# A change to a kernel

A Trainium2 kernel in raw Bass. Each change is traced through the code before it is run; then its result is given, and at the end why.

## The inputs

From the reference program:

~~~python
D_MODEL = 1024
BATCH = 1
SEQ = 256
DEPTH = 1
HEAD_DIM = 64
N_HEADS = 4
BRANCH_W = N_HEADS * HEAD_DIM
N_BRANCH = 4
Q_BLOCK = 128
CMP_BLOCK = 32
SEL_BLOCK = 64
SEL_TOPK = 16
NSA_WINDOW = 512
SWA_WINDOW = 128
SWA_KV_HEADS = 2
RET_CHUNK = 128
RMS_EPS = 1e-6
LN_EPS = 1e-5
NEG_INF = -1e30
TINY = 1e-30
FORCED_SCORE = 1e4
IN_WIDTHS = (
    BRANCH_W, 6 * HEAD_DIM, 3 * N_HEADS, BRANCH_W,
    BRANCH_W, SWA_KV_HEADS * HEAD_DIM, SWA_KV_HEADS * HEAD_DIM, BRANCH_W,
    BRANCH_W, BRANCH_W, BRANCH_W, BRANCH_W,
    BRANCH_W, BRANCH_W, BRANCH_W, BRANCH_W,
)
IN_W = sum(IN_WIDTHS)
IN_OFFSETS = tuple(int(v) for v in np.cumsum(IN_WIDTHS)[:-1])
DEPTH_2 = 2
N_A_LAYERS = DEPTH_2 // 2
N_B_LAYERS = DEPTH_2 - N_A_LAYERS
CONV_WIDTH = 31
DIFF_HEADS = 8
DIFF_HEAD_DIM = 64
DIFF_V_DIM = 2 * DIFF_HEAD_DIM
ROT_DIM = DIFF_HEAD_DIM // 4
ROPE_THETA = 500000.0
MEM_TOKENS = 256
MEM_HEADS = 4
MEM_HEAD_DIM = D_MODEL // MEM_HEADS
SUBLN_EPS = 1e-5
def setup_inputs(seed=0):
    out = dict(first_inputs(seed))
    for name, value in second_inputs(seed + 1).items():
        if name != "x":
            out[name + "_2"] = value
    return out
def setup_inputs(seed=0):
    import zlib
    import numpy as np
    out = dict(_drawn_inputs(seed))
    spreads = {}
    factors = {'b_ada': 3.063,
     'norm_g': 3.098,
     'cmp_pos': 8.0,
     'sink': 8.0,
     'norm_mix_2': 3.468,
     'norm_mem_2': 8.0,
     'norm_ffn_2': 3.117,
     'norm_final_2': 2.963,
     'conv_b_pw1_2': 5.93,
     'conv_ln_g_2': 2.907,
     'conv_ln_b_2': 5.5,
     'conv_b_pw2_2': 3.209,
     'kv_norm_2': 4.857,
     'diff_lambda_k1_2': 4.685,
     'diff_lambda_k2_2': 5.248,
     'diff_subln_g_2': 6.195}
    for name, (base, spread) in spreads.items():
        noise = np.random.default_rng([zlib.crc32(name.encode()), seed]).standard_normal(out[name].shape)
        drawn = base * np.exp(spread * noise) if base else spread * noise
        out[name] = jnp.asarray(drawn.astype(out[name].dtype))
    for name, factor in factors.items():
        out[name] = (out[name] * factor).astype(out[name].dtype)
    return out
~~~

## The kernel

This version passes the check below. Parts that the changes do not touch are left out, as marked.

~~~python
from contextlib import ExitStack
import numpy as np
import concourse.bass as bass
from concourse import mybir
F32 = mybir.dt.float32
F32R = mybir.dt.float32r
I32 = mybir.dt.int32
ALU = mybir.AluOpType
ACT = mybir.ActivationFunctionType
AX = mybir.AxisListType
P = 128
D = 1024
S = 256
NT = S // P
KT = D // P
HD = 64
NH = 4
BW = NH * HD
CMP = 32
NC = S // CMP
TAPS = 31
DH = 8
ROT = 16
MH = 4
# ... lines 25 to 27 left out
CK, CN = 4, 512
RMS_EPS, LN_EPS = 1e-6, 1e-5
NEG = -1e30
# ... lines 31 to 36 stand in the diff
W_D_Q, W_D_K, W_D_V, W_D_Z = 2700, 2956, 3212, 3468
COMMON = {"ident": (0, 128), "ones": (128, 128), "causal": (256, 256), "invfreq": (512, 8), "half": (520, 8)}
COMMON_W = 528
FIRST = {"alibi": (0, 1024), "window": (1024, 1024), "decay": (2048, 1024), "strict": (3072, 384),
         "after": (3456, 128), "cmp_bias": (3584, 64), "cmp_mask": (3648, 64), "block": (3712, 256)}
FIRST_W = 3968
def constants():
# ... lines 44 to 46 left out
    common = np.zeros((P, COMMON_W), np.float32)
# ... lines 48 to 52 left out
    first = np.zeros((P, FIRST_W), np.float32)
    k, i = np.arange(P)[:, None], np.arange(2 * P)[None, :]
    gamma = 1.0 - 2.0 ** (-5.0 - np.arange(NH))
    for h in range(NH):
        bias = -slopes[h] * rel
# ... lines 58 to 67 left out
    rows = np.arange(NH * NC)[:, None] // NC
# ... lines 69 to 73 left out
class Lane:
    def __init__(self, eng, sem):
        self.eng, self.sem, self.count, self.met, self.last = eng, sem, 0, {}, None
    def wait(self, *marks):
        for m in marks:
            if m is not None and self.met.get(m.sem.name, 0) < m.value:
                self.eng.wait_ge(m.sem, m.value)
                self.met[m.sem.name] = m.value
    def after(self, *marks):
        self.wait(self.last, *marks)
        return self.eng
    def beside(self, *marks):
        self.wait(*marks)
        return self.eng
    def done(self, instruction):
        instruction.then_inc(self.sem, 1)
        self.count += 1
        self.last = Mark(self.sem, self.count)
        return self.last
class Slot:
    def __init__(self, t):
        self.t, self.marks, self.busy = t, (), False
# ... lines 96 to 100 left out
        self.marks, self.busy = marks, False
class Ring:
    def __init__(self, tensors):
        self.slots, self.at = [Slot(t) for t in tensors], 0
    def take(self):
        self.at += 1
        slot = self.slots[(self.at - 1) % len(self.slots)]
        assert not slot.busy
        slot.busy = True
        return slot
class Loads:
    def __init__(self, lane, sem):
        self.lane, self.sem, self.sent, self.own = lane, sem, {}, {}
    def start(self, name, dst, src, *marks):
        if name not in self.own:
            self.own[name], self.sent[name] = self.sem("load_" + name), 0
        self.lane.wait(*marks)
        self.lane.eng.dma_start(dst, src).then_inc(self.own[name], 16)
        self.sent[name] += 16
        return Mark(self.own[name], self.sent[name])
class Weights:
    N_RAW, N_SPLIT = 4, 3
    def __init__(self, k, plan):
# ... lines 124 to 126 left out
        self.low = [k.sb(f"w_low{i}", [P, CK * CN], F32R) for i in range(self.N_SPLIT)]
        self.read = [None] * self.N_SPLIT
# ... lines 129 to 136 stand in the diff
        pieces, nk = self.plan[i]
        w = sum(n for _, n in pieces)
# ... lines 139 to 142 left out
        slot, at = self.raw[i % self.N_RAW], 0
# ... lines 144 to 150 left out
        k, slot, j = self.k, self.raw[i % self.N_RAW], i % self.N_SPLIT
# ... lines 152 to 155 left out
        slot.free = (v,)
        self.load(i + self.N_RAW)
    def take(self):
        if self.due is not None:
            self.split(self.due)
        i = self.used
        self.used += 1
        return self.view(self.high[i % self.N_SPLIT], i), self.view(self.low[i % self.N_SPLIT], i), self.ready[i]
# ... lines 164 to 171 left out
        self.ready, self.free = [ready] * n, [()] * n
class Norm:
    def __init__(self, k, name, layer, slot=0):
        self.k, self.gain, self.slot = k, k.load_gain(name, layer, slot), slot
        self.sums = k.stat(2 * NT)
        self.seen, self.squares = [0] * NT, {}
        self.roots = k.stat(NT)
    def take(self, n, t, mark, squares=True):
        k, at = self.k, slice(n * CN, (n + 1) * CN)
        x, hn = k.X[:, t, at], k.HN[:, t, at]
# ... lines 182 to 190 left out
    def turn(self, n, mark):
        k = self.k
        for t in range(NT):
            k.transposed(k.HN[:, t, :], [n * CN + P * i for i in range(CK)], k.H, n * CK, t, mark)
        k.hn_free = (k.pe.last,)
# ... lines 196 to 200 left out
        self.mark = p.done(p.after().tensor_tensor(self.roots, mean, k.half[:, 0:NT], ALU.pow))
    def root(self, t):
        for l in (self.k.act, self.k.vec):
            l.wait(self.mark)
        return self.roots[:, t:t + 1]
class Kernel:
    def __init__(self, nc, ctx, w):
# ... lines 208 to 210 left out
        self.pe, self.vec = lane("pe_done", nc.tensor), lane("vec_done", nc.vector)
        self.act, self.pool = lane("act_done", nc.scalar), lane("pool_done", nc.gpsimd)
        self.stream = Loads(lane("sp_done", nc.sync), self.sem)
        self.side = Loads(self.pool, self.sem)
# ... lines 215 to 217 left out
        self.small = Ring([bank(f"small{i}") for i in range(4)])
        self.stats = self.sb("stats", [P, 768])
        self.stat_at = 0
        self.late = []
    def sem(self, name):
        return self.ctx.enter_context(self.nc.semaphore(name))
    def sb(self, name, shape, dt=F32):
        return self.phase.enter_context(self.nc.sbuf_tensor(name, shape, dt))
    def stat(self, n):
        self.stat_at += n
        assert self.stat_at <= 768, self.stat_at
        return self.stats[:, self.stat_at - n:self.stat_at]
    def pair(self, name, tiles, n=S):
        return tuple(self.sb(f"{name}_{part}", [P, tiles, n], F32R)[:, :, :] for part in ("high", "low"))
    def load_gain(self, name, layer, slot=0):
        v = self.w[name] if layer is None else self.w[name][layer]
        return self.row(f"gain{slot}", self.G[slot].t[:, :], v, self.vec.last)
    def ring(self, name, n, shape):
        return Ring([self.sb(f"{name}{i}", shape) for i in range(n)])
# ... lines 237 to 243 stand in the diff
    def block(self, x, tiles, items, evacuate, order=None):
        pe = self.pe
        banks = [self.product.take() for _ in range(1 + max(i[0] for i in items))]
# ... lines 247 to 252 left out
        for first, part, complete in order:
            high, low, ready = self.weights.take()
            pe.wait(ready, *x.ready[first // CK])
# ... lines 256 to 274 left out
    def flush(self):
        late, self.late = self.late, []
        for f in late:
            f()
    def columns(self, x, tiles, evacuate, w=CN):
        def both(banks, m):
# ... lines 281 to 294 stand in the diff
        return self.vec.done(self.vec.beside(mark, a).tensor_tensor(low, src, high.bitcast(F32), ALU.subtract))
    def transposed(self, src, cols, x, tile0, t, mark, scale=None):
        for g in range(0, len(cols), 4):
            part = cols[g:g + 4]
            bank = self.small.take()
            self.pe.wait(mark, *bank.free)
# ... lines 301 to 308 left out
            self.vec.wait(*x.free[chunk])
# ... lines 310 to 317 left out
    def row(self, name, dst, vector, *marks):
        return self.side.start(name, dst, vector.rearrange("(a n) -> a n", a=1).broadcast_to((P, vector.shape[0])), *marks)
    def inverse_root(self, sums, width, eps, mark, scale=1.0):
        n = sums.shape[1]
        mean, root = self.stat(n), self.stat(n)
        p = self.pool
        m = p.done(p.after(mark).tensor_scalar(mean, sums, 1.0 / width, eps, ALU.mult, ALU.add))
        m = p.done(p.after(m).tensor_tensor(root, mean, self.half[:, 0:n], ALU.pow))
        if scale != 1.0:
            m = p.done(p.after(m).tensor_scalar(root, root, scale, None, ALU.mult))
        return root, m
    def normed(self, x_marks, gain, gain_mark, out, shift=None):
        marks = []
# ... lines 331 to 339 left out
    def norm_operand(self, x_marks, gain, gain_mark, x, shift=None):
        self.act.wait(*self.hn_free)
        marks = self.normed(x_marks, gain, gain_mark, self.HN, shift)
        for t in range(NT):
            self.transposed(self.HN[:, t, :], [P * i for i in range(KT)], x, 0, t, marks[t])
        self.hn_free = (self.pe.last,)
    def add_to_x(self, n, t, bank, m):
        V, x = self.vec, self.X[:, t, n * CN:(n + 1) * CN]
        v = V.done(V.beside(m).tensor_tensor(x, x, bank.t[:, :], ALU.add))
        bank.free = (v,)
# ... lines 350 to 354 left out
    def copy_to(self, dst_of, func=ACT.Copy, scale_of=None):
        def evacuate(t, bank, m):
            dst = dst_of(t)
            scale = 1.0 if scale_of is None else scale_of(t)
            a = self.act.done(self.act.beside(m).activation(dst, bank.t[:, 0:dst.shape[-1]], func, scale=scale))
            bank.free = (a,)
            self.copied = a
        return evacuate
    def run(self, tasks, fill=(), limit=3):
# ... lines 364 to 373 left out
        for _ in fill:
            pass
    def softmax_rows(self, bank, m, nh, nk, bias, scale, floor=None):
        V, A = self.vec, self.act
        slot = self.rows_ring.take()
# ... lines 379 to 381 left out
        bank.free = (v,)
        top, neg, sums = self.stat(nh), self.stat(nh), self.stat(nh)
# ... lines 384 to 391 left out
    def turn(self, pieces, mark, done_with):
        bank, slot = self.small.take(), self.turned.take()
        self.pe.wait(mark, *bank.free)
        for i, p in enumerate(pieces):
            tr = self.nc.tensor.transpose(bank.t[:, i * P:(i + 1) * P], p, self.ident)
        m = self.pe.done(tr)
        done_with.free = (m,)
        n = P * len(pieces)
# ... lines 400 to 405 stand in the diff
        k.phase = phase
# ... lines 407 to 444 stand in the diff
            return v.rearrange("p (a b) -> p a b", a=dims[0]) if dims else v
# ... lines 446 to 458 stand in the diff
        q_c, k_c = k.sb("q_c", [HD, NH, S]), k.sb("k_c", [HD, NH, S])
        q_d, k_d = k.sb("q_d", [HD, NH, S]), k.sb("k_d", [HD, NH, S])
# ... lines 461 to 469 left out
        merged = k.sb("merged", [P, NT, D])
        sig = Ring([k.HN[:, i, :].rearrange("p (t n) -> p t n", t=NT) for i in range(NT)])
        A.wait(*k.hn_free)
        y_ring = k.ring("y", 2, two)
        y_op = [Operand(*k.pair(f"y_op{i}", BW // P)) for i in range(2)]
        made = {}
# ... lines 476 to 480 left out
            def evacuate(banks, m):
                for i in range(4):
                    a = heads(banks[i // 2], S * (i % 2), (q, kk)[i // 2], 2 * (i % 2), m)
                    banks[i // 2].free = (a,)
                made[name] = a
# ... lines 486 to 488 left out
            def evacuate(t, bank, m):
                A.done(A.beside(m).activation(vt[:, t, :], bank.t[:, 0:w_v], ACT.Copy))
                a = A.done(A.beside(m).activation(zt[:, t, :], bank.t[:, w_v:w_v + w_z], ACT.Silu))
                bank.free = (a,)
                made[name] = a
            return evacuate
        def block_c3():
            inner = vz_block(v_b, z["b"], "b_v")
            def evacuate(banks, m):
                made["b_k"] = heads(banks[0], 0, k_b, 0, m)
                banks[0].free = (made["b_k"],)
                for t in range(NT):
                    inner(t, banks[1 + t], m)
            return k.block(k.H, KT, [(0, 0, None, 0, P)] + [(1 + t, 0, t, P, 384) for t in range(NT)], evacuate)
        def block_c2():
            def evacuate(banks, m):
                for i in range(2):
                    a = heads(banks[0], S * i, q_b, 2 * i, m)
                banks[0].free = (a,)
                for t in range(NT):
                    a = A.done(A.beside(m).activation(z["a"][:, t, :], banks[1 + t].t[:, 0:BW], ACT.Silu))
                    banks[1 + t].free = (a,)
                made["b_q"] = a
            return k.block(k.H, KT, [(0, S * i, None, BW + P * i, P) for i in range(2)]
                           + [(1 + t, 0, t, 0, BW) for t in range(NT)], evacuate)
        def block_c1():
            def evacuate(banks, m):
# ... lines 516 to 525 left out
            items = [(0, 0, None, 0, P), (0, S, None, P, P)]
# ... lines 527 to 529 left out
        def block_c0():
            def evacuate(banks, m):
                for i in range(2):
                    a = heads(banks[0], S * i, q_a, 2 * i, m)
                banks[0].free = (a,)
                a = A.done(A.beside(m).activation(cmp_t[:, :], banks[1].t[:, 0:S], ACT.Copy))
# ... lines 536 to 561 stand in the diff
        def finish(branch, y, mark, op):
            V.wait(made[{"a": "b_q", "b": "b_v", "c": "c_v", "d": "d_v"}[branch]])
            for t in range(NT):
                v = V.done(V.after(mark).tensor_tensor(y.t[:, t, :], y.t[:, t, :], z[branch][:, t, :], ALU.mult))
            def turn():
                for t in range(NT):
                    k.transposed(y.t[:, t, :], [0, P], op, 0, t, v)
                y.free = (k.pe.last,)
# ... lines 570 to 576 left out
        def mix_keys(slot, mark, v, h, y):
            bank = k.small.take()
            k.pe.wait(mark, *bank.free)
# ... lines 580 to 596 left out
        def retention_norm(y):
# ... lines 598 to 601 left out
            sq = slot.t[:, :].rearrange("p (g d) -> p g d", d=HD)
# ... lines 603 to 612 left out
        def stick(h, y):
# ... lines 614 to 616 left out
            zt, sp, strict = slot.t[:, 0:n], soft.t[:, 0:n], table("strict")
# ... lines 618 to 620 left out
            A.done(A.after().activation(sp, sp, ACT.Exp, scale=-1.0))
            a = A.done(A.after().activation(sp, sp, ACT.Ln, bias=1.0))
# ... lines 623 to 628 stand in the diff
            after, ones = table("after"), k.ones
            T.matmul(bank.t[:, 0:S], after, sp[:, 0:S], start=True, stop=True, skip_group_check=True)
# ... lines 631 to 690 left out
        sink = k.sb("sink_row", [P, NH])
        V.wait(k.row("sink", sink[:, :], w["sink"][0]))
        def compressed(y):
            bank = k.small.take()
            k.pe.wait(l3, *bank.free)
# ... lines 696 to 703 left out
            for j in range(2):
                bank = k.small.take()
                r = slice(j * HD, (j + 1) * HD)
                k.pe.wait(v, l1, *bank.free)
# ... lines 708 to 717 left out
            k.pe.wait(a, v, l2, *b0.free, *b1.free)
# ... lines 719 to 743 left out
            v = V.done(V.after(m, *slot.free).scalar_tensor_tensor(s, bank.t[:, 0:n], HD ** -0.5, table("cmp_bias"), ALU.mult, ALU.add))
# ... lines 745 to 748 left out
            V.done(V.after(a).tensor_tensor(s, s, table("cmp_mask"), ALU.mult))
# ... lines 750 to 775 left out
        def chain(*gens):
            for g in gens:
                yield from g
        def all_of(gen):
            for _ in gen:
                pass
# ... lines 782 to 807 stand in the diff
        k.run([softmax_group(q_a, lambda h: kk[:, :], lambda h, j: vv[:, j, :], "alibi", hs, t, made["a_q"], Out(y.t, first, gi))
               for kk, vv, gi, first in ((k_sel, v_sel, 1, True),) for hs, t in groups]
# ... lines 810 to 833 stand in the diff
        p.done(p.after().tensor_scalar(means[:, 0:NT], means[:, 0:NT], 1.0 / D, RMS_EPS, ALU.mult, ALU.add))
# ... lines 835 to 843 left out
ORDER = (3, 2, 1, 0)
def drain(gen):
    for _ in gen:
        pass
# ... lines 848 to 859 left out
def memory_attention(k, layer, keys, values, made):
    V, A, T = k.vec, k.act, k.nc.tensor
# ... lines 862 to 873 left out
    drain(q_block(0))
    scale = (D // MH) ** -0.5
# ... lines 876 to 879 left out
    def head(h):
        bank, slot = k.small.take(), k.rows_ring.take()
        k.pe.wait(made["q", h // 2], made["keys", layer], *bank.free)
# ... lines 883 to 890 left out
        top, neg, sums, inv = k.stat(NT), k.stat(NT), k.stat(NT), k.stat(NT)
# ... lines 892 to 897 left out
        bank.free = (a,)
# ... lines 899 to 903 left out
        bank = k.small.take()
        k.pe.wait(tm, made["values", layer], *bank.free)
# ... lines 906 to 911 left out
        turned.free = (m,)
        at = slice(h * MHT, (h + 1) * MHT)
        v = k.split_operand(bank.t[:, :].rearrange("p (k n) -> p k n", n=S), m, o.high[:, at, :], o.low[:, at, :])
        bank.free = (v,)
        o.ready[h // 2] = (v,)
        made["attended"] = k.so_far()
    def fill():
        yield from q_block(1)
        yield
# ... lines 921 to 927 stand in the diff
        norm = k.next_norm
        hidden = Operand(*k.pair(f"hidden{layer}", FT))
        mids = k.ring(f"mid{layer}_", 2, [P, NT, CN])
        def up_to(slot, n):
            def evacuate(t, bank, m):
                w = slot.w
                v = V.done(V.beside(m, slot.gated).scalar_tensor_tensor(slot.t[:, t, 0:w], bank.t[:, slot.at:slot.at + w], norm.root(t),
                                                                        slot.t[:, t, 0:w], ALU.mult, ALU.mult))
                bank.free = (v,)
                def turn():
                    k.transposed(slot.t[:, t, :], [P * i for i in range(w // P)], hidden, n * (CN // P), t, v)
                    slot.free = (k.pe.last,)
                k.late.append(turn)
            return evacuate
        full = FF // CN
        for n in range(full):
            slot = mids.take()
            slot.w, slot.at = CN, 0
            def gate_to(t, bank, m):
                A.wait(*slot.free)
                k.copy_to(lambda t: slot.t[:, t, :], ACT.Silu, norm.root)(t, bank, m)
# ... lines 949 to 954 stand in the diff
            A.wait(*slot.free)
# ... lines 956 to 958 left out
        drain(k.columns(k.H, KT, last))
        k.next_norm = following()
        for n in range(D // CN):
            drain(k.columns(hidden, FT, k.add_block(n)))
# ... lines 963 to 966 left out
def conv_layer(k, w, mem, kv, made):
    V, A, T = k.vec, k.act, k.nc.tensor
    with ExitStack() as phase:
# ... lines 970 to 974 left out
        sig = k.ring("glu", 2, [P, 2, S])
# ... lines 976 to 987 left out
        k.hn_free = (k.pe.last,)
# ... lines 989 to 1005 left out
        ready, marks = {}, {}
        def tap_steps(tiles):
            for tap in range(TAPS):
                for i, f in enumerate(tiles):
                    if tap > 0 and i % 2 == 0:
                        V.wait(marks[tiles[min(i + 1, len(tiles) - 1)]])
                    src, wt = u[:, f, tap:tap + S], taps[:, f, tap:tap + 1]
                    if tap == 0:
                        marks[f] = V.done(V.beside(ready[f]).tensor_scalar(y[:, f, :], src, wt, k.vcol["b_dw"][:, f:f + 1], ALU.mult, ALU.add))
# ... lines 1015 to 1043 left out
                    marks[f] = V.done(V.beside(m).tensor_scalar(y[:, f, :], bank.t[:, 0:S], k.vcol["b_dw"][:, f:f + 1], None, ALU.add))
# ... lines 1045 to 1047 left out
        def chain(*gens):
            for g in gens:
                yield from g
# ... lines 1051 to 1085 left out
        drain(pe_taps)
        drain(vec_taps)
# ... lines 1088 to 1090 left out
        bank = k.small.take()
        k.pe.wait(mean_mark, *bank.free)
        for f in order:
            k.pe.wait(marks[f])
            mm = T.matmul(bank.t[:, 0:S], mean_of[:, :], y[:, f, :], start=f == order[0], stop=f == order[-1])
        m = k.pe.done(mm)
        sq, sq_marks = k.HN[:, :, :].rearrange("p t (k n) -> p (t k) n", n=S), []
        A.wait(*k.hn_free)
        for at in halves:
            v = V.done(V.beside(m).tensor_tensor(y[:, at, :], y[:, at, :], bank.t[:, 0:S].unsqueeze(1).broadcast_to((P, CK, S)), ALU.subtract))
            sq_marks.append(A.done(A.beside(v).activation(sq[:, at, :], y[:, at, :], ACT.Square)))
        bank.free = (v,)
        next(fill, None)
        bank = k.small.take()
        k.pe.wait(*bank.free)
        for f in range(KT):
            k.pe.wait(sq_marks[f // CK])
            mm = T.matmul(bank.t[:, 0:S], mean_of[:, :], sq[:, f, :], start=f == 0, stop=f == KT - 1)
        m = k.pe.done(mm)
        k.hn_free = (m,)
        v = V.done(V.beside(m).tensor_scalar(variance[:, :], bank.t[:, 0:S], LN_EPS, None, ALU.add))
        bank.free = (v,)
        bank, root = k.small.take(), k.stat(NT)
# ... lines 1114 to 1119 left out
        bank.free = (v,)
# ... lines 1121 to 1123 left out
        bank = k.small.take()
# ... lines 1125 to 1128 left out
        for h, at in enumerate(halves):
# ... lines 1130 to 1134 left out
        bank.free = (v,)
        for h, (at, a) in enumerate(halves):
            v = V.done(V.beside(a, *o.free[h]).tensor_copy(o.high[:, at, :], y[:, at, :]))
            o.ready[h] = (V.done(V.after(v).tensor_tensor(o.low[:, at, :], y[:, at, :], o.high[:, at, :].bitcast(F32), ALU.subtract)),)
        drain(fill)
        ended = k.so_far()
        drain(k.square(o, k.add_to_x))
        k.hand_over(ended)
    k.phase = k.ctx
def rope_tables(k, w, cos, sin):
    V, A, n = k.vec, k.act, ROT // 2
    raw, pos = k.sb("positions", [P, NT], I32), k.stat(NT)
# ... lines 1147 to 1153 left out
    c1 = 6.28125
    c2 = round((TWO_PI - c1) * 2.0 ** 20) / 2.0 ** 20
    c3 = TWO_PI - c1 - c2
    for dst, quarter in ((cos, 0.25), (sin, 0.0)):
# ... lines 1158 to 1164 left out
        v = V.done(V.after().tensor_scalar(r, r, -3.1415925, None, ALU.max))
# ... lines 1166 to 1171 stand in the diff
        k.phase = phase
        norm = k.next_norm
        vals, out = k.sb("vals", [P, NT, D]), k.sb("attended", [P, NT, D])
        tok = out
# ... lines 1176 to 1193 stand in the diff
            heads = tok[:, t, n * CN:(n + 1) * CN].rearrange("p (h d) -> p h d", d=HD)
# ... lines 1195 to 1207 left out
        def to_heads(dst, name):
            def evacuate(n, t, bank, m):
# ... lines 1210 to 1212 left out
                def turn():
# ... lines 1214 to 1226 left out
        drain(k.square(k.H, to_heads(kt_, "k")))
# ... lines 1228 to 1234 left out
        drain(k.square(k.H, to_vals))
        drain(k.square(k.H, to_heads(qt, "q")))
        k.flush()
        k.pe.wait(made["k"], made["v"], made["q"])
        scale = HD ** -0.5
# ... lines 1240 to 1309 left out
        def fill():
# ... lines 1311 to 1319 left out
            drain(project)
# ... lines 1321 to 1328 left out
def weight_plan(w):
    plan = []
    def add(m, *blocks, tiles=KT):
        for cols in blocks:
            plan.extend(chunks(m, tiles, cols))
    def square(m):
        for f in range(0, KT, CK):
            for c in range(0, D, CN):
                plan.append(chunks(m, KT, [(c, CN)])[f // CK])
# ... lines 1338 to 1344 stand in the diff
        for c in range(0, D, CN):
            add(w["w_merge"][0, i], [(c, CN)])
            add(w["w_br"][0, i], [(c, CN)], tiles=BW // P)
    merge(3)
    add(w_in, [(W_A_KV + 2 * HD, 268)], [(W_A_Q, 384)])
    merge(2)
    merge(1)
    merge(0)
    square(w["w_out"][0])
    pw1 = w["conv_w_pw1_2"][0]
    add(pw1, *[[(c, S), (D + c, S)] for c in range(0, D, S)])
    def memory(layer):
# ... lines 1357 to 1370 left out
        even(d, tiles=FT)
# ... lines 1372 to 1383 left out
def build(nc, w, out):
# ... lines 1385 to 1391 stand in the diff
        k.ident, k.ones, k.causal, k.invfreq, k.half = (const(n) for n in ("ident", "ones", "causal", "invfreq", "half"))
# ... lines 1393 to 1421 stand in the diff
            mem = Operand(*k.pair("mem", KT))
            for layer in range(2):
                with ExitStack() as kv_phase:
# ... lines 1425 to 1427 left out
                    with ExitStack() as inner:
# ... lines 1429 to 1435 stand in the diff
            stored = k.stream.start("result", out[0, t * P:(t + 1) * P, :], k.HN[:, t, :], marks[t])
        k.stream.lane.wait(stored)
# ... lines 1438 to 1443 left out
def kernel(**inputs):
# ... lines 1445 to 1447 left out
    common, first = constants()
    arrays = {name: np.ascontiguousarray(inputs[name]) for name in _INS}
    arrays.update(common_constants=common, first_constants=first)
# ... lines 1451 to 1457 left out
~~~

## The check

Each version is built for the chip and then run in the instruction-level simulator with its race detector on. The run must end, and the outputs must be finite and agree with the reference within bounds. A version can fail by a data race, a semaphore race, a deadlock, NaN or inf, wrong values, a read of memory that it has not written, or a refusal by the build. The simulator fills memory that was never written with NaN and refuses most reads of bytes that still belong to an earlier tile. The race detector takes semaphore waits and drains, with what follows from them, as order. Queue order serves between TensorE's matmuls and transposes, except in the row-tile case below; on another engine it does not order a compute instruction's write after an earlier compute instruction's read, whatever the distance. It also counts as data races, when nothing orders them, two engines on one PSUM bank and 32-partition quadrant, reads included; two matmuls from different row tiles of one tiling mode into one bank and quadrant; and two Pool instructions in which different Q7 cores both read or both write the same 16 partitions, the cores being counted from each operand's start partition. A wait on an engine's compute instruction covers its earlier compute instructions. Most reads of SBUF or PSUM bytes last written under another tensor's name are refused, padding included.

## Change 1, to the kernel above

~~~diff
--- before.py
+++ after.py
@@ -31,6 +31,9 @@
 TINY = 1e-30
 LAMBDA_INIT = 0.8 - 0.6 * float(np.exp(-0.3))
 TWO_PI = 2.0 * float(np.pi)
+VECTORS = {"b_pw1": ("conv_b_pw1_2", 2 * KT), "b_dw": ("conv_b_dw_2", KT), "ln_g": ("conv_ln_g_2", KT), "ln_b": ("conv_ln_b_2", KT),
+           "subln_g": ("diff_subln_g_2", 1)}
+N_VECTOR_ROWS = sum(n for _, n in VECTORS.values())
 W_A_Q, W_A_KV, W_A_G, W_A_Z = 0, 256, 640, 652
 W_B_Q, W_B_K, W_B_V, W_B_Z = 908, 1164, 1292, 1420
 W_C_Q, W_C_K, W_C_V, W_C_Z = 1676, 1932, 2188, 2444
@@ -129,8 +132,10 @@
         self.ready = {}
         self.loaded = {}
         self.used, self.due = 0, None
+    def begin(self):
         for i in range(self.N_RAW):
             self.load(i)
+    def begin_splits(self):
         for i in range(self.N_SPLIT):
             self.split(i)
     def view(self, t, i):
@@ -237,7 +242,7 @@
     def so_far(self):
         return [l.last for l in (self.pe, self.vec, self.act, self.pool)]
     def hand_over(self, marks):
-        for l in (self.pe, self.vec, self.act, self.pool):
+        for l in (self.vec, self.act, self.pool):
             l.wait(*marks)
     def everyone(self):
         self.hand_over(self.so_far())
@@ -281,14 +286,14 @@
             for t in range(NT):
                 evacuate(t, banks[t], m)
         return self.block(x, tiles, [(t, 0, t, 0, w) for t in range(NT)], both)
-    def square(self, x, evacuate):
+    def square(self, x, evacuate=None, both=None):
         done = []
-        def both(banks, m):
+        def each(banks, m):
             n = len(done)
             done.append(n)
             for t in range(NT):
                 evacuate(n, t, banks[t], m)
-        return self.block(x, KT, [(2 * n + t, 0, t, 0, CN) for n in range(2) for t in range(NT)], both,
+        return self.block(x, KT, [(2 * n + t, 0, t, 0, CN) for n in range(2) for t in range(NT)], both or each,
                           [(first, (2 * n, 2 * n + 1), first + CK == KT) for first in range(0, KT, CK) for n in range(2)])
     def split_operand(self, src, mark, high, low):
         a = self.act.done(self.act.beside(mark).activation(high, src, ACT.Copy))
@@ -400,6 +405,12 @@
         a = self.act.done(self.act.after(m, *slot.free).activation(slot.t[:, 0:n], bank.t[:, 0:n], ACT.Copy))
         bank.free = (a,)
         return slot, a
+def load_vectors(k, w):
+    at, k.vcol = 0, {}
+    for name, (source, n) in VECTORS.items():
+        k.vectors_loaded = k.side.start("vectors", k.vector_rows[at:at + n, :], w[source][0].rearrange("(k p) -> k p", p=P))
+        k.vcol[name] = k.vector_cols[:, at:at + n]
+        at += n
 def first_block(k, w):
     nc, V, A, T = k.nc, k.vec, k.act, k.nc.tensor
     with ExitStack() as phase:
@@ -407,38 +418,70 @@
         gate = k.sb("gate", [P, D])
         with ExitStack() as inner:
             k.phase = inner
-            names = {"norm_g": w["norm_g"][0], "b_shift": w["b_ada"][0, 0:D], "b_scale": w["b_ada"][0, D:2 * D],
-                     "b_gate": w["b_ada"][0, 2 * D:3 * D]}
-            rows = {n: k.sb("row_" + n, [P, D]) for n in names}
-            loaded = {n: k.row(n, rows[n][:, :], names[n]) for n in names}
+            bias, norm_g = k.sb("b_ada", [1, 3 * D]), k.sb("norm_g", [P, D])
+            bias_loaded = k.side.start("b_ada", bias[:, :], w["b_ada"][0:1, :])
+            g_loaded = k.row("norm_g", norm_g[:, :], w["norm_g"][0])
+            k.x_loaded = k.side.start("x", k.X[:, :, :], w["x"][0].rearrange("(t p) n -> p t n", p=P))
+            load_vectors(k, w)
+            crow, c_silu = k.sb("c_row", [KT, P]), k.sb("c_silu", [P, KT])
+            c_loaded = k.stream.start("c", crow[:, :], w["c"][0].rearrange("(k p) -> k p", p=P))
+            k.weights.begin()
+            bank = k.small.take()
+            k.pe.wait(c_loaded)
+            m = k.pe.done(T.transpose(bank.t[:, 0:KT], crow[:, :], k.ident[0:KT, 0:KT]))
             ch, cl = k.pair("cond", KT, P)
-            c_silu = k.sb("c_silu", [P, KT])
-            a = A.done(A.after(k.columns_ready).activation(c_silu[:, :], k.vcol["c"], ACT.Silu))
+            a = A.done(A.after(m).activation(c_silu[:, :], bank.t[:, 0:KT], ACT.Silu))
+            bank.free = (a,)
             wide = c_silu[:, :].unsqueeze(2).broadcast_to((P, KT, P))
             v = V.done(V.after(a).tensor_copy(ch, wide))
             v = V.done(V.after(v).tensor_tensor(cl, wide, ch.bitcast(F32), ALU.subtract))
             c_op = Operand(ch, cl, (v,))
-            def part(n, base, dst):
+            k.weights.begin_splits()
+            def to_rows(base, n, dst):
+                at = slice(n * CN, (n + 1) * CN)
                 def evacuate(banks, m):
-                    at = slice(n * CN, (n + 1) * CN)
-                    V.wait(loaded["b_" + base], loaded["norm_g"])
-                    v = V.done(V.after(m).tensor_tensor(dst[:, at], banks[0].t[:, :], rows["b_" + base][:, at], ALU.add))
-                    banks[0].free = (v,)
+                    bank = banks[0]
+                    k.pe.wait(bias_loaded)
+                    at_b = ("shift", "scale", "gate").index(base) * D + n * CN
+                    m = k.pe.done(T.matmul(bank.t[:, :], k.ones[0:1, :], bias[:, at_b:at_b + CN], start=False, stop=True, skip_group_check=True))
                     if base == "scale":
-                        v = V.done(V.after().scalar_tensor_tensor(dst[:, at], dst[:, at], 1.0, rows["norm_g"][:, at], ALU.add, ALU.mult))
+                        v = V.done(V.beside(m, g_loaded).scalar_tensor_tensor(dst[:, at], bank.t[:, :], 1.0, norm_g[:, at], ALU.add, ALU.mult))
+                    else:
+                        v = V.done(V.beside(m).tensor_copy(dst[:, at], bank.t[:, :]))
+                    bank.free = (v,)
                     k.mod_mark = v
-                return evacuate
-            for base, dst in (("scale", k.G[0].t), ("shift", k.G[1].t), ("gate", gate)):
-                for n in range(D // CN):
-                    for _ in k.block(c_op, KT, [(0, 0, 0, 0, CN)], part(n, base, dst)):
-                        pass
-                if base == "shift":
-                    k.norm_operand([k.x_loaded], k.G[0].t[:, :], k.mod_mark, k.H, k.G[1].t[:, :])
+                    if base == "shift":
+                        for t in range(NT):
+                            hn = k.HN[:, t, at]
+                            V.done(V.after(root_mark).scalar_tensor_tensor(hn, k.X[:, t, at], root[:, t:t + 1], k.G[0].t[:, at], ALU.mult, ALU.mult))
+                            v = V.done(V.after().tensor_tensor(hn, hn, dst[:, at], ALU.add))
+                        def turn():
+                            for t in range(NT):
+                                k.transposed(k.HN[:, t, :], [n * CN + P * i for i in range(CK)], k.H, n * CK, t, v)
+                            k.hn_free = (k.pe.last,)
+                        k.late.append(lambda: k.late.append(turn))
+                drain(k.block(c_op, KT, [(0, 0, 0, 0, CN)], evacuate))
+            for n in range(D // CN):
+                to_rows("scale", n, k.G[0].t)
+                if n == 0:
+                    sums = k.stat(NT)
+                    for t in range(NT):
+                        a = A.done(A.after(k.x_loaded).activation(k.HN[:, t, :], k.X[:, t, :], ACT.Square, accum_out=sums[:, t:t + 1]))
+                    root, root_mark = k.inverse_root(sums, D, RMS_EPS, a)
+                to_rows("shift", n, k.G[1].t)
+            for n in range(D // CN):
+                to_rows("gate", n, gate)
+            k.flush()
             gate_mark = k.mod_mark
             k.everyone()
         k.phase = phase
         c1 = k.sb("first_constants", [P, FIRST_W])
-        c1_mark = k.side.start("first", c1[:, :], w["first_constants"])
+        c1_marks = {}
+        def load_tables(names, *marks):
+            at, end = FIRST[names[0]][0], sum(FIRST[names[-1]])
+            mark = k.side.start("tables_" + names[0], c1[:, at:end], w["first_constants"][:, at:end], *marks)
+            c1_marks.update((n, mark) for n in names)
+        load_tables(["decay"])
         def table(name, *dims):
             at, n = FIRST[name]
             v = c1[:, at:at + n]
@@ -446,13 +489,6 @@
         w1 = [k.G[i].t[:, :].rearrange("p (t m) -> p t m", m=HD) for i in range(2)]
         w2, span = k.sb("cmp_w2", [P, HD]), CMP // 2
         pos = k.sb("cmp_pos", [CMP, P])
-        for j in range(2):
-            for i in range(2):
-                l1 = k.side.start("cmp_w1", w1[i][j * HD:(j + 1) * HD, :, :],
-                                  w["cmp_w1"][0, j].rearrange("(t d) m -> d t m", d=HD)[:, i * span:(i + 1) * span, :], V.last)
-        l2 = k.side.start("cmp_w2", w2[:, :], w["cmp_w2"][0].rearrange("j d m -> (j d) m"))
-        l3 = k.side.start("cmp_pos", pos[:, 0:HD], w["cmp_pos"][0, 0])
-        l3 = k.side.start("cmp_pos", pos[:, HD:P], w["cmp_pos"][0, 1])
         k.rows_ring = k.ring("rows", 2, [P, 512])
         k.turned = k.ring("turned", 2, [P, 512])
         two = [P, NT, BW]
@@ -536,26 +572,29 @@
                 banks[1].free = (a,)
                 made["a_q"] = a
             return k.block(k.H, KT, [(0, 0, None, 0, P), (0, S, None, P, P), (1, 0, None, 2 * P, P)], evacuate)
-        def merge(i, x):
-            for n in range(D // CN):
-                slot = sig.take()
-                A.wait(*slot.free)
-                yield from k.columns(k.H, KT, k.copy_to(lambda t: slot.t[:, t, :], ACT.Sigmoid))
-                sig_mark = k.copied
-                def evacuate(t, bank, m):
-                    at = merged[:, t, n * CN:(n + 1) * CN]
-                    g = slot.t[:, t, :]
-                    if i == ORDER[0]:
-                        v = V.done(V.after(m, sig_mark).tensor_tensor(at, g, bank.t[:, :], ALU.mult))
-                    else:
-                        v = V.done(V.after(m, sig_mark).tensor_tensor(g, g, bank.t[:, :], ALU.mult))
-                        v = V.done(V.after().tensor_tensor(at, at, g, ALU.add))
-                    bank.free = (v,)
-                    slot.free = (v,)
-                    made["merged"] = v
-                if i == ORDER[-1] and n == 1:
-                    turn_merged(0)
-                yield from k.columns(x, BW // P, evacuate)
+        def merge_gate(i, n):
+            slot = sig.take()
+            A.wait(*slot.free)
+            yield from k.columns(k.H, KT, k.copy_to(lambda t: slot.t[:, t, :], ACT.Sigmoid))
+            made["gate", n] = slot, k.copied
+        def merge_branch(i, n, x):
+            slot, mark = made["gate", n]
+            def evacuate(t, bank, m):
+                at = merged[:, t, n * CN:(n + 1) * CN]
+                g = slot.t[:, t, :]
+                if i == ORDER[0]:
+                    v = V.done(V.after(m, mark).tensor_tensor(at, g, bank.t[:, :], ALU.mult))
+                else:
+                    v = V.done(V.after(m, mark).tensor_tensor(g, g, bank.t[:, :], ALU.mult))
+                    v = V.done(V.after().tensor_tensor(at, at, g, ALU.add))
+                bank.free = (v,)
+                slot.free = (v,)
+                made["merged"] = v
+            yield from k.columns(x, BW // P, evacuate)
+        def merge(i, x, blocks=range(D // CN)):
+            for n in blocks:
+                yield from merge_gate(i, n)
+                yield from merge_branch(i, n, x)
         def turn_merged(n):
             for t in range(NT):
                 k.transposed(merged[:, t, :], [n * CN + P * i for i in range(CK)], k.H, n * CK, t, made["merged"])
@@ -623,6 +662,7 @@
             V.done(V.after(a).scalar_tensor_tensor(sp, zt, 0.0, sp, ALU.max, ALU.add))
             V.done(V.after().tensor_tensor(zt, zt, sp, ALU.subtract))
             v = V.done(V.after().tensor_tensor(sp, sp, strict, ALU.mult))
+            yield
             yield
             bank = k.small.take()
             k.pe.wait(v, *bank.free)
@@ -782,26 +822,40 @@
         all_of(qk_block(q_d, k_d, "d_qk"))
         all_of(k.columns(k.H, KT, vz_block(v_d, z["d"], "d_v")))
         k.pe.wait(made["d_v"])
-        V.wait(c1_mark)
+        V.wait(c1_marks["decay"])
+        load_tables(["strict", "after"], made["d_v"])
+        load_tables(["window"])
+        for j in range(2):
+            for i in range(2):
+                l1 = k.side.start("cmp_w1", w1[i][j * HD:(j + 1) * HD, :, :],
+                                  w["cmp_w1"][0, j].rearrange("(t d) m -> d t m", d=HD)[:, i * span:(i + 1) * span, :], made["d_v"])
+        l2 = k.side.start("cmp_w2", w2[:, :], w["cmp_w2"][0].rearrange("j d m -> (j d) m"))
+        l3 = k.side.start("cmp_pos", pos[:, 0:HD], w["cmp_pos"][0, 0])
+        l3 = k.side.start("cmp_pos", pos[:, HD:P], w["cmp_pos"][0, 1])
         y = y_ring.take()
         A.wait(*y.free)
         k.run([retention(h, y.t) for h in range(NH)],
               chain(qk_block(q_c, k_c, "c_qk"), k.columns(k.H, KT, vz_block(v_c, z["c"], "c_v"))))
         finish("d", y, retention_norm(y.t), y_op[0])
-        k.pe.wait(made["c_v"], c1_mark)
+        for l in (V, k.pe):
+            l.wait(made["c_v"], c1_marks["strict"])
         A.wait(k.pe.last, V.last)
+        load_tables(["alibi"], made["c_v"])
+        load_tables(["cmp_bias", "cmp_mask", "block"])
         y = y_ring.take()
         A.wait(*y.free)
-        k.run([stick(h, y.t) for h in range(NH)], chain(block_c3(), block_c2(), merge(3, y_op[0])))
+        k.run([stick(h, y.t) for h in range(NH)], chain(block_c3(), block_c2(), merge(3, y_op[0])), 2)
         finish("c", y, made["y_c"], y_op[1])
         k.pe.wait(made["b_v"], made["b_q"])
+        V.wait(c1_marks["window"])
         y = y_ring.take()
         V.wait(*y.free)
         k.run([softmax_group(q_b, lambda h: k_b[:, h // 2, :], lambda h, j: v_b[:, j, (h // 2) * HD:(h // 2 + 1) * HD],
                              "window", hs, t, made["b_q"], Out(y.t, True, use_sink=True)) for hs, t in groups],
-              chain(block_c1(), block_c0(), merge(2, y_op[1])))
+              chain(block_c1(), block_c0(), merge(2, y_op[1], [0])))
         finish("b", y, V.last, y_op[0])
         k.pe.wait(made["a_kv"], made["a_q"])
+        V.wait(c1_marks["alibi"], c1_marks["block"])
         V.wait(made["a_kv"], k.pe.last)
         y = y_ring.take()
         V.wait(*y.free)
@@ -810,24 +864,37 @@
               + [compressed(y.t)]
               + [softmax_group(q_a, lambda h: k_win[:, :], lambda h, j: v_win[:, j, :], "alibi", hs, t, made["a_q"], Out(y.t, False, 2))
                  for hs, t in groups],
-              merge(1, y_op[0]))
+              chain(merge(2, y_op[1], [1]), merge(1, y_op[0])))
         finish("a", y, V.last, y_op[1])
-        all_of(merge(0, y_op[1]))
+        all_of(merge(0, y_op[1], [0]))
+        all_of(merge_gate(0, 1))
+        turn_merged(0)
+        all_of(merge_branch(0, 1, y_op[1]))
         k.late.append(lambda: turn_merged(1))
         g1, g2 = (k.load_gain(n, i, j) for n, i, j in (("final_g", None, 0), ("norm_mix_2", 0, 1)))
         squares = k.stat(2 * 2 * NT)
         junk = c1[:, 0:CN]
-        def to_x(n, t, bank, m):
-            at, i = slice(n * CN, (n + 1) * CN), n * NT + t
-            x, hn = k.X[:, t, at], k.HN[:, t, at]
-            v = V.done(V.beside(m, gate_mark).tensor_tensor(hn, bank.t[:, :], gate[:, at], ALU.mult))
-            bank.free = (v,)
-            v = V.done(V.after().tensor_tensor(x, x, hn, ALU.add))
-            A.done(A.after(v).activation(junk, x, ACT.Square, accum_out=squares[:, i:i + 1]))
-            v = V.done(V.after(g1, A.last).tensor_tensor(x, x, k.G[0].t[:, at], ALU.mult))
-            A.done(A.after(v).activation(junk, x, ACT.Square, accum_out=squares[:, 2 * NT + i:2 * NT + i + 1]))
-            V.done(V.after(g2).tensor_tensor(hn, x, k.G[1].t[:, at], ALU.mult))
-        all_of(k.square(k.H, to_x))
+        done = []
+        def to_x(banks, m):
+            n = len(done)
+            done.append(n)
+            at = slice(n * CN, (n + 1) * CN)
+            x, hn = ([b[:, t, at] for t in range(NT)] for b in (k.X, k.HN))
+            for t in range(NT):
+                v = V.done(V.beside(m, gate_mark).tensor_tensor(hn[t], banks[t].t[:, :], gate[:, at], ALU.mult))
+                banks[t].free = (v,)
+                v = V.done(V.after().tensor_tensor(x[t], x[t], hn[t], ALU.add))
+                i = n * NT + t
+                sq = A.done(A.after(v).activation(junk, x[t], ACT.Square, accum_out=squares[:, i:i + 1]))
+            for t in range(NT):
+                v = V.done(V.beside(g1, sq).tensor_tensor(x[t], x[t], k.G[0].t[:, at], ALU.mult))
+                i = 2 * NT + n * NT + t
+                A.done(A.after(v).activation(junk, x[t], ACT.Square, accum_out=squares[:, i:i + 1]))
+        all_of(k.square(k.H, both=to_x))
+        for t in range(NT):
+            for n in range(D // CN):
+                at = slice(n * CN, (n + 1) * CN)
+                V.done(V.after(g2).tensor_tensor(k.HN[:, t, at], k.X[:, t, at], k.G[1].t[:, at], ALU.mult))
         p, means, k.two_roots = k.pool, k.stat(2 * NT), k.stat(2 * NT)
         s4 = squares.rearrange("p (s n t) -> p s n t", s=2, n=2)
         p.done(p.after(A.last).tensor_tensor(means.rearrange("p (s t) -> p s t", s=2), s4[:, :, 0, :], s4[:, :, 1, :], ALU.add))
@@ -921,7 +988,7 @@
         yield from k.square(o, k.add_to_x)
     k.next_norm = Norm(k, "norm_ffn_2", layer, 1)
     k.run([head(h) for h in range(MH)], fill())
-def feed_forward(k, layer, following):
+def feed_forward(k, layer, beside, following):
     V, A = k.vec, k.act
     with ExitStack() as phase:
         k.phase = phase
@@ -949,6 +1016,8 @@
                 slot.gated = k.copied
             drain(k.columns(k.H, KT, gate_to))
             drain(k.columns(k.H, KT, up_to(slot, n)))
+            if n == 0:
+                beside()
         slot = mids.take()
         slot.w, slot.at = FF - full * CN, FF - full * CN
         def last(t, bank, m):
@@ -1166,6 +1235,21 @@
         a = A.done(A.after(v).activation(dst, r, ACT.Sin))
         V.wait(a)
     return a
+def lambda_and_rope(k, w, made):
+    V, A = k.vec, k.act
+    cos, sin = k.stat(NT * ROT // 2), k.stat(NT * ROT // 2)
+    rope_tables(k, w, cos, sin)
+    lrow = k.sb("lambda_rows", [P, 4, HD])
+    for i, n in enumerate(("q1", "k1", "q2", "k2")):
+        l = k.row("lambda", lrow[:, i, :], w[f"diff_lambda_{n}_2"][0])
+    e, neg_lam = k.stat(2), k.stat(1)
+    V.done(V.after(l).tensor_tensor(lrow[:, 0, :], lrow[:, 0, :], lrow[:, 1, :], ALU.mult))
+    V.done(V.after().tensor_tensor(lrow[:, 1, :], lrow[:, 2, :], lrow[:, 3, :], ALU.mult))
+    v = V.done(V.after().tensor_reduce(e, lrow[:, 0:2, :], AX.X, ALU.add))
+    a = A.done(A.after(v).activation(e, e, ACT.Exp))
+    V.done(V.after(a).tensor_tensor(neg_lam, e[:, 1:2], e[:, 0:1], ALU.subtract))
+    V.done(V.after().tensor_scalar(neg_lam, neg_lam, LAMBDA_INIT, None, ALU.subtract))
+    made["rope"] = cos, sin, neg_lam
 def differential_layer(k, w, mem, kv, made):
     V, A, T = k.vec, k.act, k.nc.tensor
     with ExitStack() as phase:
@@ -1176,18 +1260,7 @@
         qt, kt_ = k.sb("q_t", [P, DH, S]), k.sb("k_t", [P, DH, S])
         k.rows_ring = k.ring("drows", 4, [P, 512])
         k.turned = k.ring("dturned", 2, [P, 512])
-        cos, sin = k.stat(NT * ROT // 2), k.stat(NT * ROT // 2)
-        rope_tables(k, w, cos, sin)
-        lrow = k.sb("lambda_rows", [P, 4, HD])
-        for i, n in enumerate(("q1", "k1", "q2", "k2")):
-            l = k.row("lambda", lrow[:, i, :], w[f"diff_lambda_{n}_2"][0])
-        e, neg_lam = k.stat(2), k.stat(1)
-        V.done(V.after(l).tensor_tensor(lrow[:, 0, :], lrow[:, 0, :], lrow[:, 1, :], ALU.mult))
-        V.done(V.after().tensor_tensor(lrow[:, 1, :], lrow[:, 2, :], lrow[:, 3, :], ALU.mult))
-        v = V.done(V.after().tensor_reduce(e, lrow[:, 0:2, :], AX.X, ALU.add))
-        a = A.done(A.after(v).activation(e, e, ACT.Exp))
-        V.done(V.after(a).tensor_tensor(neg_lam, e[:, 1:2], e[:, 0:1], ALU.subtract))
-        V.done(V.after().tensor_scalar(neg_lam, neg_lam, LAMBDA_INIT, None, ALU.subtract))
+        cos, sin, neg_lam = made["rope"]
         tok_free = [()]
         def rotate(t, n, mark):
             r, nh = ROT // 2, DH
@@ -1338,7 +1411,7 @@
     def even(m, tiles=KT):
         add(m, *[[(c, CN)] for c in range(0, D, CN)], tiles=tiles)
     ada, w_in = w["w_ada"][0], w["w_in"][0]
-    add(ada, *[[(c, CN)] for c in (D, D + CN, 0, CN, 2 * D, 2 * D + CN)])
+    add(ada, *[[(c, CN)] for c in (D, 0, D + CN, CN, 2 * D, 2 * D + CN)])
     add(w_in, [(W_D_Q, 512)], [(W_D_V, 512)], [(W_C_Q, 512)], [(W_C_V, 512)])
     add(w_in, [(W_B_K, 512)], [(W_A_Z, 512)])
     def merge(i):
@@ -1385,7 +1458,7 @@
     with ExitStack() as ctx:
         k = Kernel(nc, ctx, w)
         common = k.sb("common", [P, COMMON_W])
-        common_mark = k.side.start("common", common[:, :], w["common_constants"])
+        common_mark = k.stream.start("common", common[:, :], w["common_constants"])
         def const(name):
             at, n = COMMON[name]
             return common[:, at:at + n]
@@ -1393,29 +1466,19 @@
         k.X, k.HN = k.sb("X", [P, NT, D]), k.sb("HN", [P, NT, D])
         k.G = [Slot(k.sb(f"gain{i}", [P, D])) for i in range(2)]
         k.H = Operand(*k.pair("H", KT))
+        k.weights = Weights(k, weight_plan(w))
         k.next_norm = None
         k.hn_free, k.x_marks, made = (), [], {}
-        k.x_loaded = k.side.start("x", k.X[:, :, :], w["x"][0].rearrange("(t p) n -> p t n", p=P))
-        vectors = [("c", w["c"][0]), ("b_pw1", w["conv_b_pw1_2"][0]), ("b_dw", w["conv_b_dw_2"][0]),
-                   ("ln_g", w["conv_ln_g_2"][0]), ("ln_b", w["conv_ln_b_2"][0]), ("subln_g", w["diff_subln_g_2"][0])]
-        n_rows = sum(v.shape[0] // P for _, v in vectors)
-        rows, cols, at = k.sb("vector_rows", [n_rows, P]), k.sb("vector_cols", [P, n_rows]), 0
-        k.vcol = {}
-        for name, v in vectors:
-            n = v.shape[0] // P
-            loaded = k.side.start("vectors", rows[at:at + n, :], v.rearrange("(k p) -> k p", p=P))
-            k.vcol[name] = cols[:, at:at + n]
-            at += n
-        k.weights = Weights(k, weight_plan(w))
+        k.vector_rows, k.vector_cols = k.sb("vector_rows", [N_VECTOR_ROWS, P]), k.sb("vector_cols", [P, N_VECTOR_ROWS])
+        for l in (k.pe, k.pool, k.vec):
+            l.wait(common_mark)
+        first_block(k, w)
         bank = k.small.take()
-        k.pe.wait(common_mark, loaded)
-        k.pool.wait(common_mark)
-        k.vec.wait(common_mark)
-        m = k.pe.done(nc.tensor.transpose(bank.t[:, 0:n_rows], rows[:, :], k.ident[0:n_rows, 0:n_rows]))
-        k.columns_ready = k.vec.done(k.vec.after(m).tensor_copy(cols[:, :], bank.t[:, 0:n_rows]))
-        bank.free = (k.columns_ready,)
-        k.act.wait(k.columns_ready)
-        first_block(k, w)
+        k.pe.wait(k.vectors_loaded)
+        m = k.pe.done(nc.tensor.transpose(bank.t[:, 0:N_VECTOR_ROWS], k.vector_rows[:, :], k.ident[0:N_VECTOR_ROWS, 0:N_VECTOR_ROWS]))
+        columns = k.vec.done(k.vec.after(m).tensor_copy(k.vector_cols[:, :], bank.t[:, 0:N_VECTOR_ROWS]))
+        bank.free = (columns,)
+        k.act.wait(columns)
         with ExitStack() as phase:
             k.phase = phase
             k.junk = k.sb("junk", [P, CN])
@@ -1429,7 +1492,10 @@
                         k.phase = inner
                         memory_attention(k, layer, *kv, made)
                         k.hand_over(made["attended"] + [k.pe.last])
-                feed_forward(k, layer, (lambda: Norm(k, "kv_norm_2", None)) if layer == 0 else (lambda: None))
+                if layer == 0:
+                    feed_forward(k, 0, lambda: lambda_and_rope(k, w, made), lambda: Norm(k, "kv_norm_2", None))
+                else:
+                    feed_forward(k, 1, lambda: None, lambda: None)
         gain = k.load_gain("norm_final_2", None)
         marks = k.normed(k.x_marks, k.G[0].t[:, :], gain, k.HN)
         for t in range(NT):
~~~

### Trace

1. Hunks in order.
- `VECTORS`: 16+8+8+8+1 = 41 rows.
- `Weights.begin` and `begin_splits`: the same loads and splits, issued later.
- `hand_over`: PE no longer waits.
- `square`: takes a `both` callback.
- `load_vectors`: five DMAs on one semaphore.
- `first_block` head: `c` is transposed alone, biases enter by a K=1 matmul, scale and shift interleave, and HN is normed by halves.
- Tables: `c1` is loaded in five parts; the `cmp_*` loads move.
- `merge`: split into gate and branch.
- `stick`: one more yield, limit 2.
- `to_x`: phased over t; the G1 product moves to the end.
- `feed_forward`: gains `beside`, which runs lambda and rope early.
- Weight plan: ada order changes.
- `build`: `common` moves to the SP queue; the vector transpose follows `first_block`.

2. `hand_over` without PE. PE writes only PSUM, as the Trainium skill's PSUM page says, so a reused SBUF address cannot be overwritten by PE. The WAR direction needs the writers to wait for PE, and V, A and Pool still wait on `so_far()`, which includes `pe.last`. PE reads of new tensors wait on their producer marks where printed (`mean_mark`, `sq_marks`, `made["k"]`).

3. Start. `k.pe.wait(c_loaded)` and the earlier PE wait on `common_mark` cover `crow` [8,128] and `ident[0:8,0:8]`. The bank is the first of `small`, so nothing earlier owns it. A waits m, V waits a, and `c_op` carries v. `begin()` precedes `begin_splits()`, and both precede the first take. Plan order is D, 0, D+CN, CN, 2D, 2D+CN; the code consumes scale0, shift0, scale1, shift1, gate0, gate1. These match.

4. Bias matmul: `ones[0:1, :]` by `bias[:, at_b:at_b+CN]`, K=1, M=128, N=512 fp32, one bank. `at_b` is 0, 512 for shift, 1024, 1536 for scale, 2048, 2560 for gate, the last ending at 3072. Does `start=False` add? The block just wrote all 512 columns of that bank, so the bits are set; the PSUM page says such a matmul accumulates. PE order holds between it and the block's full-array matmuls, which are not another row tile of the same tiling mode. V waits the new m, and `bank.free=(v,)` follows. V reads one PSUM input only.

5. Norm in `first_block`. A squares X into HN after `x_loaded`, Pool computes root after a, and V waits `root_mark`. That orders V after A's HN writes and the X load. G0's half was written by an earlier V instruction, and `after` waits V's last. For n=0 only columns 0..511 of G0 and G1 are used, both filled. Does the closure's v cover both t? It is the last add, t=1, and a wait on V covers t=0. The turn needs two flushes: for n=1, gate0 and gate1 follow, with a final `k.flush()`. If block flushes once per call, none is left. The flush inside block is left out, but the printed final flush and the next block bound the remainder.

6. End of `inner`. `bias`, `norm_g`, `crow`, `ch` and `cl` are released. Pool waited on PE, V, A before `load_tables(["decay"])`, and DMAs into them were all waited by consumers.

7. Table ranges: decay 2048..3072; strict+after 3072..3584; window 1024..2048; alibi 0..1024; cmp_bias..block 3584..3968. All 3968 columns are covered. V waits decay before retention; V and PE wait strict before `stick`; V waits window, then alibi and block. PE use of a late table, if any, would come behind V marks in the printed flow; those lines are left out. G0/G1 as `w1`: their last readers are V instructions before `everyone()`, which Pool waited on. `l1` = 64, `l3` = 32 are full sums. Pool's waits on `d_v` and `c_v` name ACT marks already issued, so no cycle.

8. Merge. Branch 2 is cut into [0] and [1] with the two weight pairs consumed in plan order. `merge(2,[1])` reads `y_op[1]` before `finish("a")` queues its rewrite. The `made["gate", n]` slot is taken and freed once each. `turn_merged(0)` still stands between gate and branch of n=1. Slots of `y_ring` go 0,1,0,1, each freed by a turn flushed in between.

9. `stick`: the added yield sits before the `small.take()`, so no bank is held longer. The limit falls from 3 to 2, which keeps the number of live row slots at 2.

10. `to_x`. First loop: hn product, wait, x add, A square. Second loop: `V.beside(g1, sq)`. Does V's read of x[1] follow its own add? sq on A waited that v, so the wait on sq carries it; x[0] was earlier on V. A's first read of x is also complete before V overwrites it. Indices are n*2+t and 4+n*2+t, matching `(s n t)`. The final HN loop uses `V.after(g2)`, so X is settled; A only reads X.

11. Vector transpose in `build`: `bank = k.small.take()` and `k.pe.wait(k.vectors_loaded)`, with no `*bank.free`. It was the first use of the ring and now is not. Could an earlier reader still be on the bank? The last printed takes are `turn_merged(0)`, two banks, and `turn_merged(1)`, two banks, so the ring of four returns to the bank of `turn_merged(0)`, t=0. Its content is read by the split's A copy and V subtract, which produce H chunk 0. The square runs `pe.wait(ready, *x.ready[first // CK])`, so PE waited the V mark, which itself waited A. That orders the reads before the transpose. Lines 835 to 843 are left out; a take there would shift the bank, but none is printed.

12. The transpose waits sem 80 for 41 rows; V copies into `vector_cols`; A waits. V's tap reads come behind `ready[f]`, downstream of A.

13. `lambda_and_rope` allocates in the feed-forward phase: `lrow` is 1 KiB plus small tensors. Pool had waited `made["attended"] + [k.pe.last]` before that phase, so the DMA into `lrow` is ordered after old readers. V waits l, A waits v, V waits a. cos, sin and neg_lam lie in `stats`, which persists. The stat count gains nothing visible beyond moved calls. The SBUF total cannot be formed from the printed lines.

14. Forecast: the riskiest access is the unguarded transpose bank in `build`; the line `pe.wait(ready, *x.ready[first // CK])` closes it for the printed sequence. The remaining accesses close on printed waits. A pass is expected, with the left-out tail of `first_block` as the main doubt.

Verdict before the run: it passes the check (chance of passing: 70 in 100).

### Result

The version passed the check.

## Why change 1 passed

A near version failed with a data race:

~~~text
RaceCondition: Single-core race (core 0)
WRITE(sink_row) without proper synchronization with prior op READ(w_low0) which is PE instruction #181, but this WRITE is only synchronized with PE instructions through #161. The current op is SDMA packets on SWDGE queue 0 (qPoolDynamic) engines 0,1,2,3,4,5,6,7,8,9,10,11,12,13,14,15 (#6 on engine 0).
Prior Instruction I-470 :  PE Matmult out=[dt.float32@product2_set+256:[[512, 128], [1, 256]]] in=[dt.float32r@H_high_set+512:[[2048, 128], [1, 256]], dt.float32r@w_low0_set+1152:[[2048, 128], [1, 128]]] start_tensor_calc=False stop_tensor_calc=True tile_size=(128, 128) tile_position=(0, 0) 
[cut]
~~~

From that version to this one (the hunks that bear on the fault; 9 others are left out):

~~~diff
--- before.py
+++ after.py
@@ -130,6 +133,8 @@
         self.loaded = {}
         self.used, self.due = 0, None
+    def begin(self):
         for i in range(self.N_RAW):
             self.load(i)
+    def begin_splits(self):
         for i in range(self.N_SPLIT):
             self.split(i)
@@ -408,12 +419,12 @@
         with ExitStack() as inner:
             k.phase = inner
-            names = {"b_shift": w["b_ada"][0, 0:D], "norm_g": w["norm_g"][0], "b_scale": w["b_ada"][0, D:2 * D],
-                     "b_gate": w["b_ada"][0, 2 * D:3 * D]}
-            rows = {n: k.sb("row_" + n, [P, D]) for n in names}
-            loaded = {n: k.row(n, rows[n][:, :], names[n]) for n in names}
+            bias, norm_g = k.sb("b_ada", [1, 3 * D]), k.sb("norm_g", [P, D])
+            bias_loaded = k.side.start("b_ada", bias[:, :], w["b_ada"][0:1, :])
+            g_loaded = k.row("norm_g", norm_g[:, :], w["norm_g"][0])
             k.x_loaded = k.side.start("x", k.X[:, :, :], w["x"][0].rearrange("(t p) n -> p t n", p=P))
+            load_vectors(k, w)
             crow, c_silu = k.sb("c_row", [KT, P]), k.sb("c_silu", [P, KT])
             c_loaded = k.stream.start("c", crow[:, :], w["c"][0].rearrange("(k p) -> k p", p=P))
-            k.weights = Weights(k, weight_plan(w))
+            k.weights.begin()
             bank = k.small.take()
             k.pe.wait(c_loaded)
@@ -426,17 +437,18 @@
             v = V.done(V.after(v).tensor_tensor(cl, wide, ch.bitcast(F32), ALU.subtract))
             c_op = Operand(ch, cl, (v,))
-            sums = k.stat(NT)
-            for t in range(NT):
-                a = A.done(A.after(k.x_loaded).activation(k.HN[:, t, :], k.X[:, t, :], ACT.Square, accum_out=sums[:, t:t + 1]))
-            root, root_mark = k.inverse_root(sums, D, RMS_EPS, a)
+            k.weights.begin_splits()
             def to_rows(base, n, dst):
                 at = slice(n * CN, (n + 1) * CN)
                 def evacuate(banks, m):
-                    V.wait(loaded["b_" + base], loaded["norm_g"])
-                    v = V.done(V.after(m).tensor_tensor(dst[:, at], banks[0].t[:, :], rows["b_" + base][:, at], ALU.add))
-                    banks[0].free = (v,)
+                    bank = banks[0]
+                    k.pe.wait(bias_loaded)
+                    at_b = ("shift", "scale", "gate").index(base) * D + n * CN
+                    m = k.pe.done(T.matmul(bank.t[:, :], k.ones[0:1, :], bias[:, at_b:at_b + CN], start=False, stop=True, skip_group_check=True))
+                    if base == "scale":
+                        v = V.done(V.beside(m, g_loaded).scalar_tensor_tensor(dst[:, at], bank.t[:, :], 1.0, norm_g[:, at], ALU.add, ALU.mult))
+                    else:
+                        v = V.done(V.beside(m).tensor_copy(dst[:, at], bank.t[:, :]))
+                    bank.free = (v,)
                     k.mod_mark = v
-                    if base == "scale":
-                        V.done(V.after().scalar_tensor_tensor(dst[:, at], dst[:, at], 1.0, rows["norm_g"][:, at], ALU.add, ALU.mult))
                     if base == "shift":
                         for t in range(NT):
@@ -1447,25 +1467,17 @@
         k.G = [Slot(k.sb(f"gain{i}", [P, D])) for i in range(2)]
         k.H = Operand(*k.pair("H", KT))
+        k.weights = Weights(k, weight_plan(w))
         k.next_norm = None
         k.hn_free, k.x_marks, made = (), [], {}
-        vectors = [("b_pw1", w["conv_b_pw1_2"][0]), ("b_dw", w["conv_b_dw_2"][0]),
-                   ("ln_g", w["conv_ln_g_2"][0]), ("ln_b", w["conv_ln_b_2"][0]), ("subln_g", w["diff_subln_g_2"][0])]
+        k.vector_rows, k.vector_cols = k.sb("vector_rows", [N_VECTOR_ROWS, P]), k.sb("vector_cols", [P, N_VECTOR_ROWS])
         for l in (k.pe, k.pool, k.vec):
             l.wait(common_mark)
         first_block(k, w)
-        n_rows = sum(v.shape[0] // P for _, v in vectors)
-        rows, cols, at = k.sb("vector_rows", [n_rows, P]), k.sb("vector_cols", [P, n_rows]), 0
-        k.vcol = {}
-        for name, v in vectors:
-            n = v.shape[0] // P
-            loaded = k.side.start("vectors", rows[at:at + n, :], v.rearrange("(k p) -> k p", p=P))
-            k.vcol[name] = cols[:, at:at + n]
-            at += n
         bank = k.small.take()
-        k.pe.wait(loaded)
-        m = k.pe.done(nc.tensor.transpose(bank.t[:, 0:n_rows], rows[:, :], k.ident[0:n_rows, 0:n_rows]))
-        k.columns_ready = k.vec.done(k.vec.after(m).tensor_copy(cols[:, :], bank.t[:, 0:n_rows]))
-        bank.free = (k.columns_ready,)
-        k.act.wait(k.columns_ready)
+        k.pe.wait(k.vectors_loaded)
+        m = k.pe.done(nc.tensor.transpose(bank.t[:, 0:N_VECTOR_ROWS], k.vector_rows[:, :], k.ident[0:N_VECTOR_ROWS, 0:N_VECTOR_ROWS]))
+        columns = k.vec.done(k.vec.after(m).tensor_copy(k.vector_cols[:, :], bank.t[:, 0:N_VECTOR_ROWS]))
+        bank.free = (columns,)
+        k.act.wait(columns)
         with ExitStack() as phase:
             k.phase = phase
~~~

The weakest point is where the weight buffers are allocated. `Weights` takes them with `k.sb(f"w_low{i}", ...)`, and `sb` enters them on `self.phase`.

In the near version, `k.weights = Weights(k, weight_plan(w))` stood under `k.phase = inner`. The buffers were therefore returned when `inner` closed, although every later block still splits into them and multiplies from them. Later tensors such as `sink_row` could then receive the same bytes.

The message names that pair: the Pool-queue DMA that writes `sink_row`, against PE #181, a matmul of `H_high` by `w_low0`. The DMA is ordered only through PE #161. `k.row("sink", ...)` passes no mark, and the `everyone()` after the gate blocks is likely what gives #161.

This version constructs `Weights` in `build`, beside `k.X` and `k.H` and before `first_block` changes the phase. Inside `inner` it calls only `k.weights.begin()` and `k.weights.begin_splits()`. The loads and splits stay late while the allocation outlives the phase. The kernel before the change also constructed it in `build`, ahead of `first_block(k, w)`, and that protected it.

The deciding rule comes from the code: a tensor lives as long as the stack in `k.phase` when `sb` is called. The message confirms the overlap.

On a chip. No chip run of this version is shown, and a pass in the simulator leaves that open.

The trace in hindsight. Step 3 came nearest the decisive point: it followed `begin()`, `begin_splits()` and the order of the plan. It did not ask in which phase the weight buffers are allocated, so the risk that broke the near version was left unexamined. Step 6 listed tensors that `inner` releases (`bias`, `norm_g`, `crow`, `ch`, `cl`) and rightly had no weight buffers in it, but did not say why. The recounts hold: 41 rows, semaphore values 80, 64 and 32, 3968 table columns, 1 KiB for `lrow`. Steps 5, 11 and 13 leaned on left-out lines: the flush inside `block`, any take in the tail of `first_block`, and the space total. The pass settles all three for the checker.

To carry over. When a constructor that allocates buffers is moved or split so that its loads start later, check which phase stack is current at the allocation and whether every later user of the buffers lies inside that phase.
